# A change to a kernel

A Trainium2 kernel in Tile. Each change is traced through the code before it is run; then its result is given, and at the end why.

## The inputs

From the reference program:

~~~python
D_MODEL = 1024
BATCH = 1
SEQ = 256
DEPTH = 2
HEAD_DIM = 64
MEM_DIM = D_MODEL // 4
MEM_HEADS = MEM_DIM // HEAD_DIM
MEM_LEN = 256
FOX_DIM = D_MODEL - MEM_DIM
FOX_HEADS = FOX_DIM // HEAD_DIM
CONV_DIM = D_MODEL - MEM_DIM
CONV_WIDTH = 31
Q_BLOCK = 128
D_FF = ((8 * D_MODEL // 3 + 127) // 128) * 128
N_EXPERTS = 8
TOP_K = 2
EXPERT_FF = 7 * D_MODEL // 2
EXPERT_BLOCK = 128
N_FOX = (DEPTH + 1) // 2
N_CONV = DEPTH // 2
EPS = 1e-6
NEG_INF = -1e30
DEPTH_2 = 1
CHUNK = 64
N_DIFF_HEADS = 4
N_SB_HEADS = 8
DIFF_WIDTH = N_DIFF_HEADS * 2 * HEAD_DIM
SB_WIDTH = N_SB_HEADS * HEAD_DIM
MIX_WIDTH = DIFF_WIDTH + SB_WIDTH
IN_WIDTH = 3 * MIX_WIDTH
D_FF_2 = 4 * D_MODEL
ROPE_THETA = 10000.0
NORM_EPS = 1e-6
N_MOD = 6
_drawn_inputs = setup_inputs
def setup_inputs(seed=0):
    out = dict(first_inputs(seed))
    for name, value in second_inputs(seed + 1).items():
        if name != "x":
            out[name + "_2"] = value
    return out
def setup_inputs(seed=0):
    import zlib
    import numpy as np
    out = dict(_drawn_inputs(seed))
    spreads = {}
    factors = {'norm_mix': 3.631,
     'norm_mem': 8.0,
     'g_mq': 8.0,
     'g_mk': 8.0,
     'fox_g_q': 8.0,
     'fox_g_k': 7.895,
     'conv_b_in': 3.987,
     'conv_dw_b': 3.052,
     'conv_ln_g': 4.541,
     'conv_ln_b': 5.178,
     'ada_b_2': 3.416,
     'mix_norm_g_2': 8.0,
     'lambda_q1_2': 8.0,
     'lambda_k1_2': 8.0,
     'lambda_k2_2': 8.0,
     'diff_subln_g_2': 158.892,
     'ffn_norm_g_2': 18.603,
     'final_norm_g_2': 23.795}
    for name, (base, spread) in spreads.items():
        noise = np.random.default_rng([zlib.crc32(name.encode()), seed]).standard_normal(out[name].shape)
        drawn = base * np.exp(spread * noise) if base else spread * noise
        out[name] = __import__('jax').numpy.asarray(drawn.astype(out[name].dtype))
    for name, factor in factors.items():
        out[name] = (out[name] * factor).astype(out[name].dtype)
    return out
~~~

## The kernel

This version passes the check below. Parts that the changes do not touch are left out, as marked.

~~~python
import math
from contextlib import ExitStack
import numpy as np
import concourse.bass as bass
import concourse.tile as tile
from concourse import mybir
from concourse._compat import with_exitstack
F32 = mybir.dt.float32
F32R = mybir.dt.float32r
BF = mybir.dt.bfloat16
I32 = mybir.dt.int32
U32 = mybir.dt.uint32
# ... lines 13 to 19 left out
T = 256
# ... lines 21 to 29 left out
class Ring:
    def __init__(self, slots):
        self.slots = list(slots)
    def alloc(self, shape, dtype, name):
        pool, tag = s = self.slots.pop(0)
        self.slots.append(s)
# ... lines 36 to 44 left out
class Stream:
    def __init__(self, nc, specs, raw, hi, lo, ahead):
        self.nc, self.specs = nc, specs
        self.raw, self.hi, self.lo, self.ahead = raw, hi, lo, ahead
        self.tiles = {}
        self.units = [(i, a) for i, s in enumerate(specs) for a in range(0, s.a, s.na)]
# ... lines 51 to 56 left out
    def issue(self, n=None):
        while self.nd < (len(self.specs) if n is None else n):
# ... lines 59 to 63 left out
            s = self.specs[self.nd]
            t = self.raw.alloc([128, s.a, s.b], F32, "wraw")
            self.rowner[self.raw.last] = self.nd
            for src, c0, c1 in s.parts:
                self.nc.sync.dma_start(t[:, :, c0:c1], src)
            self.tiles[self.nd] = t
            self.nd += 1
    def prep(self):
# ... lines 72 to 74 left out
        s = self.specs[i]
# ... lines 76 to 78 left out
        nc.scalar.activation(h, r, AF.Copy)
# ... lines 80 to 84 left out
        self.npr += 1
        if a + s.na >= s.a:
            del self.tiles[i]
            self.freed = i + 1
            self.issue()
    def run_ahead(self, n=None):
        lim = min(self.ndone + (self.ahead if n is None else n), len(self.units))
        while self.npr < lim and all(self.owner.get(r.slots[0], -1) < self.ndone for r in (self.hi, self.lo)):
            self.prep()
    def take(self, n):
        while self.npr < self.nt + n:
            self.prep()
        u = [self.pairs.pop(self.nt + j) for j in range(n)]
        self.nt += n
        return u
    def grow(self, pool, n):
        self.hi.add([(pool, f"h{i}") for i in range(n)])
        self.lo.add([(pool, f"l{i}") for i in range(n)])
    def shrink(self, pool):
        self.hi.drop(pool)
        self.lo.drop(pool)
    def clear_of(self, pool):
        assert all(self.owner.get((pool, t), -1) < self.ndone for t in
                   [f"{a}{i}" for a in "hl" for i in range(8)])
    def done(self, n):
        self.ndone += n
        self.run_ahead()
def two_blocks(tc, A, out, stop=None):
    nc = tc.nc
    top = ExitStack()
    const = top.enter_context(tc.tile_pool(name="const", bufs=1))
    keep = top.enter_context(tc.tile_pool(name="keep", bufs=1))
    ringA = top.enter_context(tc.tile_pool(name="ringA", bufs=1))
    hlA = top.enter_context(tc.tile_pool(name="hlA", bufs=1))
    psp = top.enter_context(tc.tile_pool(name="psp", bufs=1, space=PSUM))
    dram = top.enter_context(tc.tile_pool(name="dram", bufs=1, space=DRAM))
    top.enter_context(tc.manual_schedule())
    def bank(i, shape=(128, 512)):
        return psp.tile(list(shape), F32, name=f"b{i}", tag=f"b{i}", bufs=1)
    V, S, G, PE = nc.vector, nc.scalar, nc.gpsimd, nc.tensor
    def col(w, c0, n):
        v = w.rearrange("(k p) n -> p k n", p=128)
        if n == 512:
            return [Spec([(v[:, k:k + 4, c0:c0 + n], 0, n)], 4, n, 2) for k in (0, 4)]
        if n == 256:
            return [Spec([(v[:, :, c0:c0 + n], 0, n)], 8, n, 4)]
        return [Spec([(v[:, k:k + 4, c0:c0 + n], 0, n)], 4, n, 2) for k in (0, 4)]
    def rows(w, r0, n):
        return [Spec([(w[r:r + 256, :].rearrange("(c p) n -> p c n", p=128), 0, D)], 2, D, 1)
                for r in range(r0, r0 + n, 256)]
    def blocks(n):
        return [(c, min(512, n - c)) for c in range(0, n, 512)]
    specs = []
    fw = A["fox_w_in"][0]
    for c0, n in ((2304, 268), (0, 512), (512, 512), (1024, 512), (1536, 512), (2048, 256)):
        specs += col(fw, c0, n)
    specs += col(A["w_mem_kv"][0], 0, 512)
    specs += rows(A["fox_w_out"][0], 0, D)
    def ffn_blocks(width):
        b = blocks(width)
        return b[-1:] + b[:-1] if b[-1][1] < 512 else b
    def ffn_specs(gs, down, width):
        r, prev = [], None
        for c0, n in ffn_blocks(width):
            for g in gs:
                r += col(g, c0, n)
            if prev is not None:
                r += rows(down, *prev)
            prev = (c0, n)
        return r + rows(down, *prev)
    specs += ffn_specs((A["ffn_w_gate"][0], A["ffn_w_up"][0]), A["ffn_w_down"][0], FFN_W)
    cw = A["conv_w_in"][0]
    cv = cw.rearrange("(k p) n -> p k n", p=128)
    specs += col(A["w_mem_kv"][1], 0, 512)
    for c in range(6):
        if c == MQ_AT:
            specs += col(cw, 1536, 256)
        specs.append(Spec([(cv[:, :, c * 128:c * 128 + 128], 0, 128),
                           (cv[:, :, 768 + c * 128:768 + c * 128 + 128], 128, 256)], 8, 256, 4))
    co = A["conv_w_out"][0]
    specs += rows(co, 768, 256) + rows(co, 0, 768)
    prev = None
    for e in range(NE):
        for c0, n in blocks(EXP_W):
            specs += col(A["moe_w_gate"][0, e], c0, n) + col(A["moe_w_up"][0, e], c0, n)
            if prev is not None:
                specs += rows(*prev)
            prev = (A["moe_w_down"][0, e], c0, n)
    specs += rows(*prev)
    moe_end = len(specs)
    for c0 in (1536, 2048, 2560, 0, 512, 1024):
        specs += col(A["w_in_2"][0], c0, 512)
    specs += rows(A["w_out_2"][0], 512, 512) + rows(A["w_out_2"][0], 0, 512)
    specs += ffn_specs((A["w_ff1_2"][0],), A["w_ff2_2"][0], FF2_W)
    slotsA = [(ringA, f"r{i}") for i in range(4)]
    raw = Ring(slotsA)
    W = Stream(nc, specs, raw, Ring([(hlA, f"h{i}") for i in range(5)]),
               Ring([(hlA, f"l{i}") for i in range(5)]), 4)
    x_in = A["x"][0].rearrange("(b p) d -> b p d", p=128)
    h = keep.tile([128, 2, D], F32, name="h")
    growp = top.enter_context(tc.tile_pool(name="grow", bufs=2))
    def pool(es, name, bufs, side=None):
        return es.enter_context(tc.tile_pool(name=name, bufs=bufs, side=side, reuse_waits="tile"))
    def grow_load(ap, eng=None):
        g = growp.tile([128, D], F32, name="grow")
        (eng or nc.sync).dma_start(g, ap[None, :].to_broadcast([128, D]))
        return g
    nc.sync.dma_start(h[:, 0], x_in[0])
    gmix0 = grow_load(A["norm_mix"][0])
    W.issue(1)
# ... lines 195 to 202 left out
    causal = const.tile([128, 128], BF, name="causal")
    V.tensor_scalar(causal, jp, 0.0, NEG, op0=OP.is_gt, op1=OP.mult)
# ... lines 205 to 241 left out
    def param_columns():
        b = bank(7)
        PE.transpose(b[:, 0:NR], prm, ident[0:NR, 0:NR])
        S.activation(P, b[:, 0:NR], AF.Copy)
# ... lines 246 to 261 left out
        S.activation(dst, src, AF.Square, accum_out=ss)
# ... lines 263 to 267 left out
    def split(src, hi_, lo_):
        S.activation(hi_, src, AF.Copy)
        V.tensor_tensor(lo_, src, hi_.bitcast(F32), op=OP.subtract)
    def turn(src, n, th, tl, k0, tb, banks):
        for g in range(0, n, 4):
            m = min(4, n - g)
            b = bank(banks[(g // 4) % len(banks)])
            for j in range(m):
                PE.transpose(b[:, j * 128:j * 128 + 128], src[:, (g + j) * 128:(g + j) * 128 + 128], ident)
            v = b.rearrange("p (j t) -> p j t", t=128)[:, 0:m]
            sl = slice(tb * 128, tb * 128 + 128)
            split(v, th[:, k0 + g:k0 + g + m, sl], tl[:, k0 + g:k0 + g + m, sl])
    def mm3(o, xh, xl, wh, wl, first, last):
        PE.matmul(o, xh, wh, start=first, stop=False)
        PE.matmul(o, xl, wh, start=False, stop=False)
        PE.matmul(o, xh, wl, start=False, stop=last)
    def gemm_col(o, xt, n, tbs=(0, 1), outer=False):
        th, tl = xt
        nu = 8 // (4 if n == 256 else 2)
        na = 8 // nu
        def one(u, i, tb):
            wh, wl = u
            for kk in range(na):
                k = i * na + kk
                mm3(o[tb], th[:, k, tb * 128:tb * 128 + 128], tl[:, k, tb * 128:tb * 128 + 128],
                    wh[:, kk, :], wl[:, kk, :], k == 0, k == 7)
        if outer:
            us = W.take(nu)
            for tb in tbs:
                for i, u in enumerate(us):
                    one(u, i, tb)
                    if tb == tbs[-1]:
                        W.done(1)
                    yield
        else:
            for i in range(nu):
                u = W.take(1)[0]
                for tb in tbs:
                    one(u, i, tb)
                    if tb == tbs[-1]:
                        W.done(1)
                    yield
    def gemm_row(o, ht, chunks, first, last, outer=False, tbs=(0, 1)):
# ... lines 311 to 319 left out
        if outer:
            us = W.take(nch)
            for tb in tbs:
                for i, u in enumerate(us):
# ... lines 324 to 326 left out
                    yield
        else:
            for i in range(nch):
                u = W.take(1)[0]
                for tb in tbs:
# ... lines 332 to 334 left out
                    yield
    def run(g):
        for _ in g:
            pass
    class Bg:
        def __init__(self, g=None):
            self.g = g
        def pump(self, n=1):
            for _ in range(n):
                if self.g is None:
                    return
                try:
                    next(self.g)
                except StopIteration:
                    self.g = None
        def finish(self):
            while self.g is not None:
                self.pump()
# ... lines 353 to 355 left out
    def new_xt():
        return (xtp[0].tile([128, 8, T], F32R, name="xth"), xtp[0].tile([128, 8, T], F32R, name="xtl"))
# ... lines 358 to 362 left out
    def norm_turn(src, grow, xt, tb, banks):
        turn(norm_only(src, grow), 8, xt[0], xt[1], 0, tb, banks)
    def heads_stats(pss, nh):
        ss = work.tile([128, 16], F32, name="ssh")
        for i, ps in enumerate(pss):
            sq = work.tile([128, 512], F32, name="sq")
            S.activation(sq[:, 0:nh * 64], ps, AF.Square)
            V.reduce_sum(ss[:, i * nh:i * nh + nh], sq[:, 0:nh * 64].rearrange("p (h d) -> p h d", d=64),
                         axis=AX.X)
        return rstd(ss[:, 0:len(pss) * nh], len(pss) * nh, 64)
    def heads_apply(ps, r, nh, dst):
        V.tensor_tensor(dst, ps.rearrange("p (h d) -> p h d", d=64),
                        r[:, :, None].to_broadcast([128, nh, 64]), op=OP.mult)
    def run_with(g, hooks):
        i = 0
        for _ in g:
            i += 1
            if i in hooks:
                hooks[i]()
    def heads_turn(src, w, nh, gain, dst, tb, b):
        for j in range(nh):
            PE.transpose(b[0:w, j * 128:j * 128 + 128], src[:, j, 0:w], ident)
        S.activation(dst[0:w, :, tb * 128:tb * 128 + 128],
                     b[0:w].rearrange("p (j t) -> p j t", t=128)[:, 0:nh], AF.Copy, scale=gain)
    def soft_head(ap, qT, kT, vv, kd, hq, causal_mask, Lb, O, oc, vcol, rinv, ri, vw=64,
                  copy=None):
        n0 = 128 if causal_mask is not None else 256
        L = bank(Lb)
        PE.matmul(L[:, 0:n0], qT[0:kd, hq, 0:128], kT[0:kd, hq, 0:n0], start=True,
                  stop=causal_mask is None)
        if causal_mask is not None:
            PE.matmul(L[:, 0:128], identb, causal_mask, start=False, stop=True)
        PE.matmul(L[:, n0:n0 + 256], qT[0:kd, hq, 128:256], kT[0:kd, hq, 0:256], start=True,
                  stop=causal_mask is None)
        if causal_mask is not None:
            PE.matmul(L[:, n0 + 128:n0 + 256], identb, causal_mask, start=False, stop=True)
        cell = {}
        def stats():
            mx = work.tile([128, 2], F32, name="mx", bufs=3)
            V.reduce_max(mx[:, 0:1], L[:, 0:n0], axis=AX.X, negate=True)
            V.reduce_max(mx[:, 1:2], L[:, n0:n0 + 256], axis=AX.X, negate=True)
            p = cell["p"] = ap.tile([128, 512], F32, name="p", bufs=3)
            S.activation(p[:, 0:n0], L[:, 0:n0], AF.Exp, bias=mx[:, 0:1], accum_out=rinv[:, 0, ri:ri + 1])
            S.activation(p[:, n0:n0 + 256], L[:, n0:n0 + 256], AF.Exp, bias=mx[:, 1:2],
                         accum_out=rinv[:, 1, ri:ri + 1])
            return second
        def second():
            nb = n0 // 128 + 2
            b = L
            for j in range(nb):
                PE.transpose(b[:, j * 128:j * 128 + 128], cell["p"][:, j * 128:j * 128 + 128], ident)
            pT = ap.tile([128, 512], F32, name="pT")
            (copy or V.tensor_copy)(pT[:, 0:nb * 128], b[:, 0:nb * 128])
            def third():
                n = n0 // 128
# ... lines 418 to 424 stand in the diff
    def o_norm(ap, O, rinv, h0, nh, tb, w=64):
        n = nh * w
        V.reciprocal(rinv[:, tb, h0:h0 + nh], rinv[:, tb, h0:h0 + nh])
        o = ap.tile([128, 512], F32, name="on")
        V.tensor_tensor(o[:, 0:n].rearrange("p (h d) -> p h d", d=w),
                        O[tb][:, 0:n].rearrange("p (h d) -> p h d", d=w),
                        rinv[:, tb, h0:h0 + nh, None].to_broadcast([128, nh, w]), op=OP.mult)
        return o
    def mem_load(i, m):
        g = grow_load(A["norm_mem"][i])
        for tb in range(2):
            nc.sync.dma_start(m[:, tb], A["mem"][0, tb * 128:tb * 128 + 128])
        return g, [m[:, 0], m[:, 1]]
    def mem_norm(gr):
        r = []
        for m in gr[1]:
            ss = work.tile([128, 1], F32, name="ss", bufs=4)
            x = scr.tile([128, D], F32, name="xn")
            S.activation(x, m, AF.Square, accum_out=ss)
            r.append(rstd(ss, 1, D))
        for m, q in zip(gr[1], r):
            V.scalar_tensor_tensor(m, m, q, gr[0], op0=OP.mult, op1=OP.mult)
        return gr[1]
    def mem_kv(i, o, mkT, mv, ap, Tb):
        r = heads_stats([o[tb][:, 0:256] for tb in range(2)], 4)
        for tb in range(2):
            S.activation(mv[:, tb], o[tb][:, 256:512], AF.Copy)
        def apply():
            kn = [ap.tile([128, 4, 64], F32, name="kn") for tb in range(2)]
            for tb in range(2):
                heads_apply(o[tb][:, 0:256], r[:, 4 * tb:4 * tb + 4], 4, kn[tb])
            def fin():
                for tb in range(2):
                    heads_turn(kn[tb], 64, 4, pc(f"gmk{i}", n=64), mkT, tb, bank(Tb[tb]))
            return fin
        return apply
    def mq_heads(i, o, mqT, ap, Tb):
        r = heads_stats(o, 4)
        def apply():
            qn = [ap.tile([128, 4, 64], F32, name="kn") for tb in range(2)]
            for tb in range(2):
                heads_apply(o[tb], r[:, 4 * tb:4 * tb + 4], 4, qn[tb])
            def fin():
                for tb in range(2):
                    heads_turn(qn[tb], 64, 4, gsc[0:64, 1 + i:2 + i], mqT, tb, bank(Tb[tb]))
            return fin
        return apply
    def pipeline(jobs, lag, after={}):
# ... lines 473 to 491 stand in the diff
    ap = pool(ph, "att", 2)
    a1 = pool(ph, "att1", 1)
    u0 = new_xt()
# ... lines 495 to 502 stand in the diff
    mqT = a1.tile([64, 4, T], F32, name="mqT")
    mkT = a1.tile([64, 4, T], F32, name="mkT")
    mv = a1.tile([128, 2, 256], F32, name="mv")
    dwr = [ap.tile([128, 512], F32, name="p", bufs=3) for i in range(2)]
    for i in range(2):
        nc.sync.dma_start(dwr[i][0:31, 0:384], A["conv_dw"][0, :, i * 384:i * 384 + 384])
    cs = a1.tile([128, 2, 12], F32, name="cs")
    ncs = a1.tile([128, 2, 12], F32, name="ncs")
    rinv = op_.tile([128, 2, 16], F32, name="rinv", bufs=1)
    lf = a1.tile([128, 2, 12], F32, name="lf")
    lt = a1.tile([128, 2, 12], F32, name="lt")
    o = [bank(4), bank(5)]
    g = gemm_col([o[0][:, 0:268], o[1][:, 0:268]], u0, 268, outer=True)
    for i in range(4):
        next(g)
    turn(xn1, 8, u0[0], u0[1], 0, 1, [2, 3])
    run(g)
    for tb in range(2):
        V.tensor_tensor(lf[:, tb], o[tb][:, 0:12], bfx, op=OP.add)
    st_ = {}
    st_["mq"] = mq_heads(0, [o[tb][:, 12:268] for tb in range(2)], mqT, ap, (6, 7))
    V.scalar_tensor_tensor(lt, lf, -1.0, lf, op0=OP.mult, op1=OP.max)
    S.activation(lt, lt, AF.Exp, scale=-1.0)
    S.activation(lt, lt, AF.Ln, bias=onec)
    def forget():
        V.scalar_tensor_tensor(lf, lf, 0.0, lt, op0=OP.min, op1=OP.subtract)
# ... lines 529 to 541 stand in the diff
        V.tensor_copy(cs, cb[:, 0:24].rearrange("p (b h) -> p b h", b=2))
        V.tensor_scalar(ncs, cs, -1.0, None, op0=OP.mult)
    o = [bank(2), bank(3)]
    run_with(gemm_col(o, u0, 512), {2: forget, 3: columns, 7: cumulate})
    def qk_block(o, qh, kh):
        nh = qh[1] + kh[1]
        r = heads_stats(o, 8)
        qas = []
        for tb in range(2):
            qa = ap.tile([128, 8, 66], F32, name="qa")
            G.memset(qa[:, :, 64:66], 1.0)
            if qh[1]:
                G.tensor_copy(qa[:, 0:qh[1], 65], cs[:, tb, qh[0]:qh[0] + qh[1]])
            if kh[1]:
                G.tensor_copy(qa[:, qh[1]:nh, 64], ncs[:, tb, kh[0]:kh[0] + kh[1]])
            qas.append(qa)
# ... lines 558 to 568 stand in the diff
                        heads_turn(qa[:, g:g + 4], 66, 4, P[0:66, R["fgk"]:R["fgk"] + 1],
                                   kT[:, kh[0] + g - qh[1]:kh[0] + g - qh[1] + 4], tb, b)
        return apply, fin
    ap_, fin = qk_block(o, (0, 8), (0, 0))
    o = [bank(0), bank(1)]
    run_with(gemm_col(o, u0, 512), {1: lambda: st_["mq"](), 4: ap_, 8: fin})
    ap_, fin = qk_block(o, (8, 4), (0, 4))
    mx_ = mem_norm(mld)
    mT = new_xt()
    o = [bank(2), bank(3)]
    def turn_mem0(tb):
        turn(mx_[tb], 8, mT[0], mT[1], 0, tb, [4, 5])
    run_with(gemm_col(o, u0, 512), {4: ap_, 6: lambda: turn_mem0(0), 8: fin})
    ap_, fin = qk_block(o, (0, 0), (4, 8))
    OO = {}
    oT = []
    acc0 = [[], []]
    def bg0():
        ob = [bank(0), bank(1)]
        yield from gemm_col(ob, u0, 512)
        for tb in range(2):
            S.activation(vN[:, tb, 0:512], ob[tb], AF.Copy)
        obs = [bank(6)[:, 0:256], bank(7)[:, 0:256]]
        yield from gemm_col(obs, u0, 256)
        yield
        for tb in range(2):
            S.activation(vN[:, tb, 512:768], obs[tb], AF.Copy)
        ob = [bank(0), bank(1)]
        yield from gemm_col(ob, mT, 512)
        yield
        f = mem_kv(0, ob, mkT, mv, ap, (6, 7))
        yield
        f = f()
# ... lines 602 to 608 stand in the diff
        acc0[1] += [bank(6), bank(7)]
        yield from gemm_row(acc0, oT[0], [0, 1, 2, 3], True, False, outer=True)
    bg = Bg(bg0())
    bg.pump(3)
    turn_mem0(1)
    ap_()
    bg.pump(2)
    def O_of(half):
        if half not in OO:
# ... lines 618 to 649 stand in the diff
                            acc[tb][n], op=OP.add)
    def out_proj(xt, order, add, norm, turned, acc, bks, more=0):
        es = ExitStack()
        if more:
            hlB = pool(es, "hlB", 1, "right")
            W.grow(hlB, more)
        g = gemm_row(acc, xt, order, False, True, outer=True)
        for i in range(len(order)):
            next(g)
        if more:
            W.shrink(hlB)
        add(acc, 0)
        x0 = norm(0)
        for i in range(min(5, len(order))):
            next(g)
        turned(x0, 0, bks[0:2])
        run(g)
        if more:
            W.clear_of(hlB)
        es.close()
        add(acc, 1)
        x1 = norm(1)
        return lambda: turned(x1, 1, bks[2:4])
    def dump():
        for tb in range(2):
            nc.sync.dma_start(out[0, tb * 128:tb * 128 + 128], h[:, tb])
        lv.close()
        top.close()
# ... lines 678 to 685 stand in the diff
                  lambda x, tb, bk: turn(x, 8, z0[0], z0[1], 0, tb, bk), acc0, (2, 3, 4, 5))
    po.close()
    if stop == "fox":
        t1()
        return dump()
    def ffn(xt, width, gated, t1, finish, tick=lambda: None, free=lambda b: None, near_end=lambda: None):
        with ExitStack() as es:
            fp = pool(es, "ffn", 2)
            acc = [[bank(4), bank(5)], [bank(6), bank(7)]]
            prev = None
            rot = 0
            bl = ffn_blocks(width)
            def ticked(g):
                for _ in g:
                    tick()
            for fi, (c0, n) in enumerate(bl):
                gv = [bank(rot)[:, 0:n], bank(rot + 1)[:, 0:n]]
                g = gemm_col(gv, xt, n, outer=fi == 0)
                if fi == 0:
                    for i in range(2 if n == 256 else 4):
                        next(g)
                    t1()
                ticked(g)
                hn = [fp.tile([128, 512], F32, name=f"sg{tb}") for tb in range(2)]
                for tb in range(2):
                    S.activation(hn[tb][:, 0:n], gv[tb], AF.Silu if gated else AF.Relu)
                if gated:
                    r2 = (rot + 2) % 4
                    gv = [bank(r2)[:, 0:n], bank(r2 + 1)[:, 0:n]]
                    ticked(gemm_col(gv, xt, n))
                for tb in range(2):
                    V.tensor_tensor(hn[tb][:, 0:n], gv[tb], hn[tb][:, 0:n], op=OP.mult)
                free(rot if gated else 2)
                if prev is not None:
                    ticked(gemm_row(acc, prev[0], list(range(prev[1] // 128)), prev[2], False))
                ht = (fp.tile([128, 4, T], F32R, name="hth"), fp.tile([128, 4, T], F32R, name="htl"))
                for tb in range(2):
                    turn(hn[tb], n // 128, ht[0], ht[1], 0, tb, [(rot if gated else 2) + tb])
                prev = (ht, n, fi == 0)
                rot = (rot + 2) % 4 if gated else 0
            near_end()
            g = gemm_row(acc, prev[0], list(range(prev[1] // 128)), False, True, outer=True)
            for i in range(prev[1] // 128):
                next(g)
            finish(acc, 0)
            run(g)
            finish(acc, 1)
    colsA = const.tile([128, 48], F32, name="colsA")
    ad = ExitStack()
    adp = pool(ad, "ada", 2)
# ... lines 736 to 745 left out
    def ada():
        for j in range(12):
            m = adp.tile([128, 512], F32, name="adm", bufs=3)
            for k in range(8):
                t = ada_t[2 * j + k // 4][:, k % 4]
                if k == 0:
                    S.activation(m, t, AF.Copy, scale=cs2[:, 0:1])
# ... lines 753 to 759 left out
                yield
    def ada_sum(bk):
# ... lines 762 to 765 left out
        for j in js:
            m = ada_acc.pop(j)
# ... lines 768 to 774 left out
    u1 = new_xt()
# ... lines 776 to 781 left out
    def adtick():
        nt_[0] += 1
        for _ in range(2 if nt_[0] % 8 == 0 else 1):
            if len(ada_acc) < 3:
                adg.pump(1)
# ... lines 787 to 789 left out
    def adfree(bk):
        ada_sum(bk)
        left[0] -= 1
        if left[0] == 0:
# ... lines 794 to 802 left out
            S.activation(gr, b[0:8, 0:256].rearrange("p (a b) -> p a b", a=2), AF.Copy)
            for i in range(2):
                nc.sync.dma_start(gd[8 * i:8 * i + 8], gr[:, i])
    def turn_mem():
        nonlocal gmix1
        m1_["t"] = new_xt()
        for tb in range(2):
            turn(m1_["x"][tb], 8, m1_["t"][0], m1_["t"][1], 0, tb, [2 * tb, 2 * tb + 1])
# ... lines 811 to 813 left out
    if stop == "ffn":
        for tb in range(2):
            turn(xs[tb], 8, u1[0], u1[1], 0, tb, [0, 1])
# ... lines 817 to 820 left out
    mkT = cp.tile([64, 4, T], F32, name="mkT")
    mqT = cp.tile([64, 4, T], F32, name="mqT")
    mv = cp.tile([128, 2, 256], F32, name="mv")
    rinv = cp.tile([128, 2, 4], F32, name="rinv")
    om = [bank(4), bank(5)]
    run_with(gemm_col(om, m1_["t"], 512), {3: lambda: turn(xs[0], 8, u1[0], u1[1], 0, 0, [2, 3])})
    turn(xs[1], 8, u1[0], u1[1], 0, 1, [2, 3])
# ... lines 828 to 832 left out
    def diagonals(c):
        diag[c] = []
        for w in range(PT[c]):
            d = ap.tile([128, 128], F32, name="dh", bufs=33)
            S.activation(d, ident, AF.Copy, scale=dwc[:, c, w:w + 1])
            diag[c].append(d)
            yield
    def pe_taps(c):
        b = tapb
        for w, d in enumerate(diag.pop(c)):
            if w % 4 == 3:
                yield
            PE.matmul(b[:, c % 2 * T:c % 2 * T + T], d, uT[:, c, w:w + T], start=w == 0, stop=w == PT[c] - 1)
        return b
    def dve_taps(c):
        v2 = ap.tile([128, T], F32, name="v2")
        for w in range(PT[c], 31):
# ... lines 850 to 857 left out
            yield
        V.tensor_tensor(vT[:, c], vT[:, c], v2, op=OP.add)
    mix = new_xt()
    ob4 = bank(4)
    O = [ob4[:, 0:256], ob4[:, 256:512]]
    jobs = [(lambda i=i: soft_head(ap, mqT, mkT, mv, 64, i, None, 5 + i % 3, O, i * 64, i * 64, rinv, i,
                                   copy=lambda o, x: S.activation(o, x, AF.Copy)))
# ... lines 865 to 867 left out
    def conv_in(c, tick):
        b = bank(1 + c % 2)
        us = W.take(2)
        for half in range(2):
            cc = slice(half * 128, half * 128 + 128)
            ob = b[:, half * T:half * T + T]
            for i, (wh, wl) in enumerate(us):
                for kk in range(4):
                    k = i * 4 + kk
                    PE.matmul(ob, wh[:, kk, cc], th[:, k], start=k == 0, stop=False)
                    PE.matmul(ob, wh[:, kk, cc], tl[:, k], start=False, stop=False)
                    PE.matmul(ob, wl[:, kk, cc], th[:, k], start=False, stop=k == 7)
# ... lines 880 to 888 left out
    conv_in(0, lambda: dg.pump(3))
    later = mem_kv(1, om, mkT, mv, ap, (7, 4))
    for c in range(6):
# ... lines 892 to 895 left out
        def tick():
            dg.pump(3)
            dt.pump(3)
            heads.pump(1)
        if c + 1 == MQ_AT:
            o = [bank(5), bank(6)]
            for _ in gemm_col([o[0][:, 0:256], o[1][:, 0:256]], u1, 256):
                dt.pump(2)
        if c < 5:
            conv_in(c + 1, tick)
        if c + 1 == MQ_AT:
            later()
            later = mq_heads(1, [o[tb][:, 0:256] for tb in range(2)], mqT, ap, (7, 0))
# ... lines 909 to 911 left out
        if c == MQ_AT:
            later()
            mean = bank(0)
            heads = Bg(pipeline(jobs, 2))
        for _ in pe_taps(c):
            heads.pump(1)
            dt.pump(2)
# ... lines 919 to 923 left out
        if c == 4:
            heads.finish()
            on = []
            for tb in range(2):
                on.append(o_norm(ap, O, rinv, 0, 4, tb))
                dt.pump(3)
            for tb in range(2):
                turn(on[tb], 2, mix[0], mix[1], 6, tb, [5 + tb])
# ... lines 932 to 935 left out
    og.pump(2)
    PE.matmul(mean[:, 0:T], ones, vT[:, 5], start=False, stop=True)
    og.pump(1)
# ... lines 939 to 951 left out
    for tb in range(2):
# ... lines 953 to 968 left out
    zT = new_xt()
# ... lines 970 to 979 left out
    out_proj(mix, [0, 1, 2, 3, 4, 5], residual, lambda tb: norm_only(h[:, tb], gffn1, zN[:, tb]),
             lambda x, tb, bk: turn(x, 8, zT[0], zT[1], 0, tb, bk), accc, (0, 1, 2, 3), 3)()
# ... lines 982 to 994 left out
    for tb in range(2):
# ... lines 996 to 999 left out
    for tb in range(2):
# ... lines 1001 to 1008 left out
    for tb in range(2):
        V.tensor_scalar(sel[:, tb], iota[:, 0:8], mxf[:, tb, 0:1], None, op0=OP.is_equal)
        V.tensor_scalar(oh2[:, tb], iota[:, 0:8], mxf[:, tb, 1:2], None, op0=OP.is_equal)
    for tb in range(2):
# ... lines 1013 to 1025 left out
    if NC:
        ringC = pool(rb, "ringC", 1, "right")
        W.raw.add([(ringC, f"r{i}") for i in range(NC)])
        W.until_pool.append(ringC)
        W.issue()
    def gather(e, base):
        xe = (mp.tile([128, 8, 128], F32R, name="xeh"), mp.tile([128, 8, 128], F32R, name="xel"))
        p = mp.tile([128, 2, 128], F32, name="oneh")
        for tb in range(2):
# ... lines 1035 to 1044 left out
        for tb in range(2):
            PE.transpose(b[:, tb * 128:tb * 128 + 128], p[:, tb], ident)
        pt = mp.tile([128, 256], F32, name="ptok")
        S.activation(pt, b[:, 0:256], AF.Copy)
        return xe, pt
    def combine(e, acc, pt):
        y = scr.tile([128, D], F32, name="xn")
        for n in range(2):
            S.activation(y[:, n * 512:n * 512 + 512], acc[n], AF.Copy)
        i = 0
        for tb in range(2):
# ... lines 1056 to 1061 left out
    def overflow():
        cnt = m1.tile([128, 8], F32, name="cnt")
        b = bank(0)
        for tb in range(2):
# ... lines 1066 to 1075 left out
        with tc.If(most > 128):
            for e in range(NE):
                xe, pt = gather(e, 128)
                acc = [bank(4), bank(5)]
                for fi, (c0, n) in enumerate(blocks(EXP_W)):
                    gu = []
                    for gi, nm in enumerate(("moe_w_gate", "moe_w_up")):
                        ob = bank(gi)
                        v = A[nm][0, e].rearrange("(k p) n -> p k n", p=128)
                        for k in range(0, 8, 2):
                            w = wt2()
                            nc.sync.dma_start(w, v[:, k:k + 2, c0:c0 + n])
                            for kk in range(2):
                                for part in range(2):
                                    PE.matmul(ob, xe[part][:, k + kk].bitcast(F32), w[:, kk],
                                              start=k + kk + part == 0, stop=k + kk + part == 8)
                        gu.append(ob)
# ... lines 1093 to 1096 left out
                    turn(sg, 4, ht[0], ht[1], 0, 0, [2])
                    for c in range(4):
                        w = wt2()
                        nc.sync.dma_start(w, A["moe_w_down"][0, e, c0 + c * 128:c0 + c * 128 + 128].rearrange(
# ... lines 1101 to 1111 left out
    for e in range(NE):
        xe = xes[e][0]
        for fi, (c0, n) in enumerate(bl):
            rot = 2 * ((e * len(bl) + fi) % 2)
            gb, ub = bank(rot), bank(rot + 1)
            run(gemm_col([gb], xe, n, tbs=(0,)))
            sg = mp.tile([128, 512], F32, name="sg")
            S.activation(sg, gb, AF.Silu)
            run(gemm_col([ub], xe, n, tbs=(0,)))
            V.tensor_tensor(sg, ub, sg, op=OP.mult)
            if prev is not None:
                pe_, pacc, pht, pfi = prev
                run(gemm_row([pacc], pht, list(range(4)), pfi == 0, pfi == len(bl) - 1, tbs=(0,)))
                if pfi == len(bl) - 1:
                    combine(pe_, pacc, xes.pop(pe_)[1])
# ... lines 1127 to 1129 left out
            turn(sg, 4, ht[0], ht[1], 0, 0, [rot])
# ... lines 1131 to 1134 left out
    run(gemm_row([pacc], pht, list(range(4)), False, True, tbs=(0,)))
    combine(pe_, pacc, xes.pop(pe_)[1])
# ... lines 1137 to 1142 left out
    for i, nm in enumerate(("mixg", "ffng")):
# ... lines 1144 to 1167 left out
    u2 = new_xt()
    xn0 = mod_norm(0)
    xn1 = mod_norm(1)
    mod_turn(0, xn0, u2, 0, [0, 1])
# ... lines 1172 to 1175 left out
    for i, nm in enumerate(("lambda_q1_2", "lambda_k1_2", "lambda_q2_2", "lambda_k2_2")):
# ... lines 1177 to 1202 left out
    def plain(o, tb, dst, scale):
        q = ap.tile([128, 512], F32, name="nat")
        S.activation(q, o, AF.Copy, scale=scale)
        def fin(bks):
            for g in range(2):
                heads_turn(q.rearrange("p (h d) -> p h d", d=64)[:, g * 4:g * 4 + 4], 64, 4, 1.0,
                           dst[:, g * 4:g * 4 + 4], tb, bank(bks[g]))
        return fin
    o = [bank(4), bank(5)]
    g = gemm_col(o, u2, 512, outer=True)
    for i in range(4):
        next(g)
    mod_turn(0, xn1, u2, 1, [2, 3])
    run(g)
    lq = [plain(o[tb], tb, sqT, 0.125) for tb in range(2)]
    o = [bank(2), bank(3)]
    run_with(gemm_col(o, u2, 512), {3: lambda: lq[0]([6, 7]), 5: lambda: lq[1]([6, 7])})
    lk = [plain(o[tb], tb, skT, 1.0) for tb in range(2)]
    o = [bank(0), bank(1)]
    run_with(gemm_col(o, u2, 512), {3: lambda: lk[0]([6, 7]), 5: lambda: lk[1]([6, 7])})
    for tb in range(2):
        S.activation(sv[:, tb], o[tb], AF.Copy)
    def rotate(i, ob):
        for tb in range(2):
            pv = ob[tb].rearrange("p (h d) -> p h d", d=64)
# ... lines 1228 to 1235 left out
            yield
    def turn_diff(i, dst, bk):
        for tb in range(2):
            for g in range(2):
                heads_turn(dqk[i][:, tb].rearrange("p (h d) -> p h d", d=64)[:, g * 4:g * 4 + 4], 64, 4,
                           0.125 if i == 0 else 1.0, dst[:, g * 4:g * 4 + 4], tb, bank(bk[g]))
                yield
    dT = [None, None]
    def bg2():
        obq = [bank(6), bank(7)]
        yield from gemm_col(obq, u2, 512)
        ob = [bank(0), bank(1)]
        g = gemm_col(ob, u2, 512)
        next(g)
        yield
        r = rotate(0, obq)
        for _ in range(2):
            next(g)
            next(r)
            yield
        yield from g
        yield
        yield from rotate(1, ob)
        for i, nm in enumerate(("qa", "ka")):
            dT[i] = sp_.tile([64, 8, T], F32, name=nm, bufs=1)
            yield from turn_diff(i, dT[i], (0, 1))
    bg = Bg(bg2())
    mix2 = new_xt()
    O = []
    for g in range(2):
        Z, A1 = [], []
        for i in range(4):
# ... lines 1268 to 1274 left out
            Z.append(z)
            bg.pump(1)
# ... lines 1277 to 1279 left out
            A1.append(t)
        SPt = []
        for i in range(4):
# ... lines 1283 to 1285 left out
            SPt.append(s_)
            bg.pump(1)
        for i in range(4):
# ... lines 1289 to 1292 left out
            bg.pump(1)
            S.activation(A1[i], z[:, 0:384], AF.Exp)
        if g == 0:
            O = [bank(6), bank(7)]
        for i in range(4):
            hh = 4 * g + i
            c = slice(hh * 64, hh * 64 + 64)
            PE.matmul(O[0][:, c], A1[i][:, 0:128], sv[:, 0, c], start=True, stop=True)
            PE.matmul(O[1][:, c], A1[i][:, 128:256], sv[:, 0, c], start=True, stop=False)
            PE.matmul(O[1][:, c], A1[i][:, 256:384], sv[:, 1, c], start=False, stop=True)
    bg.finish()
    os_ = [ap.tile([128, 512], F32, name="on") for tb in range(2)]
    for tb in range(2):
        S.activation(os_[tb], O[tb], AF.Copy)
    acc2 = [[], []]
    sbg = []
    def bg3():
        ob = [bank(0), bank(1)]
        yield from gemm_col(ob, u2, 512)
        yield
        for tb in range(2):
            S.activation(dv[:, tb], ob[tb], AF.Copy)
            yield
        acc2[0] = [bank(0), bank(1)]
        g = gemm_row(acc2, mix2, [4, 5, 6, 7], True, False, outer=True)
        sbg.append(g)
        for _ in range(4):
            next(g)
            yield
    bg = Bg(bg3())
    O2 = []
    def diff_job(hh):
        ps_, Ls = [], []
        def first():
            for m in range(2):
# ... lines 1328 to 1333 left out
                Ls.append(L)
        def stats():
            sm = work.tile([128, 2, 2], F32, name="sm2", bufs=3)
            for m in range(2):
# ... lines 1338 to 1344 left out
                ps_.append(p)
# ... lines 1346 to 1368 left out
    for i in range(6):
        if i < 4:
            dj[i][0]()
            bg.pump(1)
            sms[i] = dj[i][1]()
        if i == 0:
            for tb in range(2):
                bg.pump(1)
                turn(os_[tb], 4, mix2[0], mix2[1], 4, tb, [6 + tb])
            O2 += [bank(6), bank(7)]
        bg.pump(1)
        if 0 <= i - 1 < 4:
            dj[i - 1][2](sms[i - 1])
            bg.pump(1)
            wts[i - 1] = dj[i - 1][3]()
            bg.pump(1)
        if 0 <= i - 2 < 4:
            dj[i - 2][4](wts[i - 2])
            bg.pump(1)
    bg.finish()
    acc2[1] = [bank(2), bank(3)]
    od = []
    for tb in range(2):
# ... lines 1392 to 1395 left out
        od.append(rstd(ss[:, 0:4], 4, 128))
    for tb in range(2):
        o_ = ap.tile([128, 512], F32, name="on")
        ov = o_.rearrange("p (h d) -> p h d", d=128)
        V.tensor_tensor(ov, O2[tb].rearrange("p (h d) -> p h d", d=128),
                        od[tb][:, :, None].to_broadcast([128, 4, 128]), op=OP.mult)
        V.tensor_tensor(ov, ov, subg[:, None, :].to_broadcast([128, 4, 128]), op=OP.mult)
        od[tb] = o_
    run(sbg[0])
    for tb in range(2):
        turn(od[tb], 4, mix2[0], mix2[1], 0, tb, [4 + tb])
# ... lines 1407 to 1428 left out
    f2 = new_xt()
# ... lines 1430 to 1452 left out
_INS = ['x', 'mem', 'norm_mix', 'norm_mem', 'norm_ffn', 'w_mem_kv', 'g_mq', 'g_mk', 'fox_w_in', 'fox_b_f',
# ... lines 1454 to 1458 left out
def kernel(**inputs):
# ... lines 1460 to 1462 left out
    from concourse import mybir as _mybir
    from concourse.bass_utils import run_bass_kernel_spmd as _run
# ... lines 1465 to 1476 left out
~~~

## The check

Each version is built for the chip and then run in the instruction-level simulator with its race detector on. The run must end, and the outputs must be finite and agree with the reference within bounds. A version can fail by a data race, a semaphore race, a deadlock, NaN or inf, wrong values, a read of memory that it has not written, or a refusal by the build. The simulator fills memory that was never written with NaN and refuses most reads of bytes that still belong to an earlier tile. Tile gives a tile its slot at its first write; tiles of one tag take their slots in the order in which the code first writes them, while other ready work may be reordered; a deadlock over slots is found when the kernel is built. The race detector takes semaphore waits and drains, with what follows from them, as order. Queue order serves between TensorE's matmuls and transposes, except in the row-tile case below; on another engine it does not order a compute instruction's write after an earlier compute instruction's read, whatever the distance. It also counts as data races, when nothing orders them, two engines on one PSUM bank and 32-partition quadrant, reads included; two matmuls from different row tiles of one tiling mode into one bank and quadrant; and two Pool instructions in which different Q7 cores both read or both write the same 16 partitions, the cores being counted from each operand's start partition. A wait on an engine's compute instruction covers its earlier compute instructions. Most reads of SBUF or PSUM bytes last written under another tensor's name are refused, padding included.

## Change 1, to the kernel above

~~~diff
--- before.py
+++ after.py
@@ -418,7 +418,7 @@
                 for tb, js in ((0, range(n)), (1, range(n, n + 2))):
                     js = list(js)
                     for i, j in enumerate(js):
-                        PE.matmul(O[tb][:, oc:oc + vw], pT[:, j * 128:j * 128 + 128],
+                        PE.matmul((O() if callable(O) else O)[tb][:, oc:oc + vw], pT[:, j * 128:j * 128 + 128],
                                   vv[:, j - js[0], vcol:vcol + vw], start=i == 0, stop=i == len(js) - 1)
             return third
         return stats
@@ -473,19 +473,19 @@
         q2, q3 = [], []
         n = len(jobs)
         for i in range(n + lag + 1):
+            if 0 <= i - lag < n:
+                q3.append(q2.pop(0)())
+            if 0 <= i - lag - 1 < n:
+                q3.pop(0)()
+                if i - lag - 1 in after:
+                    after[i - lag - 1]()
             if i < n:
                 st = jobs[i]()
                 yield
                 q2.append(st())
+            else:
                 yield
-            if 0 <= i - lag < n:
-                q3.append(q2.pop(0)())
-                yield
-            if 0 <= i - lag - 1 < n:
-                q3.pop(0)()
-                if i - lag - 1 in after:
-                    after[i - lag - 1]()
-                yield
+            yield
     po = ExitStack()
     op_ = pool(po, "atto", 2)
     ph = ExitStack()
@@ -495,8 +495,8 @@
     mld = mem_load(0, a1.tile([128, 2, D], F32, name="memn"))
     xn0 = norm_only(h[:, 0], gmix0)
     W.run_ahead(2)
+    turn(xn0, 8, u0[0], u0[1], 0, 0, [0, 1])
     xn1 = norm_only(h[:, 1], gmix0)
-    turn(xn0, 8, u0[0], u0[1], 0, 0, [0, 1])
     qT = a1.tile([66, 12, T], F32, name="qT")
     kT = a1.tile([66, 12, T], F32, name="kT")
     vN = a1.tile([128, 2, 768], F32, name="vN")
@@ -529,13 +529,13 @@
         st_["mq"] = st_["mq"]()
     def columns():
         param_columns()
-        b = bank(5)
+        b = bank(6)
         for c in range(6):
             PE.transpose(b[:, c * 32:c * 32 + 31], dwr[c // 3][0:31, c % 3 * 128:c % 3 * 128 + 128],
                          ident[0:31, 0:31])
         S.activation(dwc, b[:, 0:192].rearrange("p (c w) -> p c w", w=32)[:, :, 0:31], AF.Copy)
     def cumulate():
-        cb = bank(4)
+        cb = bank(7)
         PE.matmul(cb[:, 0:12], utri, lf[:, 0], start=True, stop=True)
         PE.matmul(cb[:, 12:24], ones, lf[:, 0], start=True, stop=False)
         PE.matmul(cb[:, 12:24], utri, lf[:, 1], start=False, stop=True)
@@ -558,11 +558,11 @@
         def apply():
             for tb in range(2):
                 heads_apply(o[tb], r[:, 8 * tb:8 * tb + 8], 8, qas[tb][:, :, 0:64])
-        def fin():
+        def fin(bks=(6, 7)):
             for tb in range(2):
                 qa = qas[tb]
                 for g in range(0, nh, 4):
-                    b = bank(6 + (g // 4) % 2)
+                    b = bank(bks[(g // 4) % 2])
                     if g < qh[1]:
                         heads_turn(qa[:, g:g + 4], 66, 4, gsc[0:66, 0:1], qT[:, qh[0] + g:qh[0] + g + 4], tb, b)
                     else:
@@ -602,7 +602,7 @@
         yield
         yield
         f()
-        while len(oT) < 3:
+        while not oT:
             yield
         yield
         acc0[0] += [bank(0), bank(1)]
@@ -618,32 +618,33 @@
             OO[half] = [bank(4), bank(5)]
         return OO[half]
     def fox_job(i):
-        return lambda: soft_head(ap, qT, kT, vN, 66, i, causal, 2 + i % 2, O_of(i // 8), (i % 8) * 64,
+        return lambda: soft_head(ap, qT, kT, vN, 66, i, causal, 2 + i % 2, lambda: O_of(i // 8), (i % 8) * 64,
                                  i * 64, rinv, i)
     def mem_job(i):
-        return lambda: soft_head(ap, mqT, mkT, mv, 64, i, None, 2 + i % 2, O_of(1), (4 + i) * 64,
+        return lambda: soft_head(ap, mqT, mkT, mv, 64, i, None, 2 + i % 2, lambda: O_of(1), (4 + i) * 64,
                                  i * 64, rinv, 12 + i)
     jobs = [fox_job(i) for i in range(12)] + [mem_job(i) for i in range(4)]
     j1 = jobs[1]
     def with_turns():
         x = j1()
-        fin()
+        fin((4, 5))
         return x
     jobs[1] = with_turns
     on = {}
     def half0():
         for tb in range(2):
             on[tb] = o_norm(op_, OO[0], rinv, 0, 8, tb)
-    def half0_turn(tb):
-        if tb == 0:
-            oT.append(new_xt())
-        turn(on[tb], 4, oT[0][0], oT[0][1], 0, tb, [6 + tb])
-        oT.append(tb)
-    for i, _ in enumerate(pipeline(jobs, 1, {7: half0, 9: lambda: half0_turn(0), 10: lambda: half0_turn(1)})):
-        if i % 4 in (0, 2):
+    def half0_turn():
+        oT.append(new_xt())
+        for tb in range(2):
+            turn(on[tb], 4, oT[0][0], oT[0][1], 0, tb, [6 + tb])
+    for i, _ in enumerate(pipeline(jobs, 1, {7: half0, 8: half0_turn})):
+        if i % 2 == 0 or i // 2 % 3 != 2 or i >= 24:
             bg.pump(1)
+    oT = oT[0]
+    for tb in range(2):
+        on[tb] = o_norm(op_, OO[1], rinv, 8, 8, tb)
     bg.finish()
-    oT = oT[0]
     def residual(acc, tb):
         for n in range(2):
             V.tensor_tensor(h[:, tb, n * 512:n * 512 + 512], h[:, tb, n * 512:n * 512 + 512],
@@ -678,8 +679,6 @@
     ph.close()
     z0 = new_xt()
     gffn0 = grow_load(A["norm_ffn"][0])
-    for tb in range(2):
-        on[tb] = o_norm(op_, OO[1], rinv, 8, 8, tb)
     for tb in range(2):
         turn(on[tb], 4, oT[0], oT[1], 4, tb, [2 + tb])
     t1 = out_proj(oT, [4, 5, 6, 7], residual, lambda tb: norm_only(h[:, tb], gffn0),
~~~

### Trace

1. Hunks.
- H1, `third`: `O` may be a callable, resolved when the PV matmuls are written.
- H2, `pipeline`: each trip becomes second(i-lag), third(i-lag-1), `after`, first(i), yield, stats(i), yield. Every trip has two yields.
- H3: `turn(xn0, ...)` moves above `xn1 = norm_only(...)`.
- H4: `columns` moves from b5 to b6, `cumulate` from b4 to b7.
- H5: `fin` takes `bks`, default (6, 7).
- H6: bg0 waits on `not oT`.
- H7: `O_of` is lazy. `fin((4, 5))`. `half0_turn` does both tb at `after[8]`. New pump rule. o_norm of `OO[1]` comes before `bg.finish()`.
- H8: the old o_norm of `OO[1]` is removed.

2. Bank model. Every `bank(i)` call makes a new tile of tag `b{i}` with bufs=1. A new tile takes the slot at its first write and needs the earlier tile's accessors finished. A deadlock needs an access to an older tile written after the first write of a newer one.

3. H2 with lag 1, fox jobs, L in bank `2 + i % 2`.
- Trip 0: first(0) on b2, stats(0).
- Trip 1: second(0) transposes into L0, then first(1) on b3, stats(1).
- Trip 2: second(1), third(0), first(2). The new b2 comes after L0's last read, the pT copy in trip 1.
- Last trips: trip 16 runs second(15) and third(14). Trip 17 runs third(15).
- `q2` holds second(i-1) at trip i, appended in trip i-1, so no pop finds it empty.
- pT (bufs 2): pT(i-1) is written just before third(i-2) reads pT(i-2). Two are live, and pT(i-3) was read a trip earlier.
- p (bufs 3): at most two are live.

4. H2 with lag 2, the conv layer: n=4, banks `5 + i % 3` give 5, 6, 7, 5. L0's second runs in trip 2 and first(3) in trip 3, so b5 is free. The generator now has 7×2 = 14 yields against 8+4+4 = 16 before, so it ends earlier.
- The pumps come from `pe_taps` and `tick`, and `heads.finish()` at c==4 precedes o_norm.
- `O` there is `ob4`. Its first write, third(0), moves to after yield 6, from after yield 10 or so. `om[0]`, the earlier b4 tile, is last read in the apply of `mem_kv`, before `heads` is created.
- `later` uses (7, 4) in its fin. Some of the lines calling it (909-911 among them) are left out. The printed `later()` at `c == MQ_AT` precedes the creation of `heads`, and the jobs need mkT from that fin before any pump, so the earlier start stays behind it.

5. H3. xn0 is turned, then xn1 is made. This shortens xn0's life and only changes the order of issue. u0's tb=0 columns are written before `gemm_col` reads them.

6. H4. The hooks run in the order forget (2), columns (3), cumulate (7), inside the gemm on b2/b3.
- `forget` runs the mq apply, the last read of b4/b5.
- The mq fin uses (6, 7) later, at hook 1 of the next gemm.
- `columns`: `param_columns` makes a b7 tile, read by the copy into P, then b6 is written and read by the dwc copy.
- `cumulate` makes a new b7 after the P copy, and cb is read into cs at once.
- Each tile is finished before the next one of its tag. The accumulation flags are unchanged.

7. H5/H7, `fin((4, 5))` in trip 1. It writes kT heads 4..11 through new b4/b5 tiles, and kT head 4 is first read in trip 4. Does it collide with O? `O_of(0)` is now first called in third(0), trip 2, after these tiles have been copied out. The last earlier use of b4/b5, `turn_mem0(1)`, is complete in program order. The first write of O, in `third(0)`, closes this question. The late-binding `i` is a parameter of `fox_job`, so it is fixed per job.

8. `OO[1]`. third(8) runs in trip 10 and makes new b4/b5. `half0` runs in trip 9 after third(7), so OO[0] is read first. rinv columns 0..7 are written by stats(7) in trip 7. The final o_norm needs rinv 8..15 and third(15), and both precede it.

9. Pump count. Yield 2t follows first(t) and always pumps. Yield 2t+1 pumps unless t%3==2 with index < 24, which skips t=2, 5, 8, 11. bg0's yields, by pump number:
- gemm 512: 8 yields, pumps 1-8. Pumps 1-5 happen before the pipeline.
- Pump 9 copies `vN[:, tb, 0:512]`. The 256 gemm gives 4 yields, pumps 9-12, then the bare yield is 13.
- Pump 14 copies vN 512:768. The mem gemm gives 14-21, then the yield is 22.
- Pump 23 runs `mem_kv`, 24 runs apply, 25 is a yield, 26 runs fin on (6, 7).

Mapping to trips: t0 6,7; t1 8,9; t2 10; t3 11,12; t4 13,14; t5 15; t6 16,17; t7 18,19; t8 20; t9 21,22; t10 23,24; t11 25; t12 26,27.

10. vN. third(0) at the start of trip 2 reads `vN[:, j, 0:64]`. Pump 9 falls at yield 3, the end of trip 1, so the copy is written just before. Columns 512 and up are first read by third(8) in trip 10 and are written in trip 4. mv is written at pump 23, before third(12) in trip 14.

11. mkT. It is written only by the fin `f()` at pump 26. Job 12 is `mem_job(0)`. In trip 12 the order is second(11), third(10), `st = jobs[12]()`, then yield 24. So `PE.matmul(L[:, 0:n0], qT[0:kd, hq, 0:128], kT[0:kd, hq, 0:n0], ...)` with kT=mkT is written before the pump at yield 24.
- Pumps through yield 23: indices 0..23 are 24 yields, less 4 skipped (5, 11, 17, 23), which gives 20. Adding 5 gives pump 25.
- bg0 recount: `yield from gemm(mT)` 14-21; `yield` 22; `f = mem_kv` then `yield` 23; `f = f()`, then the first of two yields 24; the second yield 25; `f()` runs in pump 26.
- Line 601 `f = f()` is followed directly by line 602 `yield`, so nothing hidden lies between.
- Does the 512 gemm yield 8 times? nu = 8//2 = 4, times 2 tb gives 8, agreeing with the hooks at 8. For 256, nu = 2 gives 4.
- `bg.pump(3)` plus `bg.pump(2)` gives 5.

So `f()` is written one pump after first(12). The matmul for job 12 reads mkT head 0 before any write to that tile. The later write is ordered after the read, not before it.

12. Remaining places.
- `half0_turn` in trip 10 uses b6/b7 after obs was read at pump 14 and before the mem fin's tiles.
- `new_xt()` there comes after pump 21, the last mT matmul, in trip 9, and u0's last read is at pump 12.
- acc0 starts after pump 26.
- The `on` tag (bufs 2) is reused after the trip 10 turns.
None of these fails.

13. Weighing. The early read of mkT in trip 12 holds on every schedule. The tile has no slot and no write at that point. The builder could refuse it, but the printed lines show a read of unwritten memory, or of an earlier tile's bytes. NaN would follow only if the read were allowed. The forecast is a read of unwritten memory.

Verdict before the run: it reads memory that it has not written, or goes out of bounds (chance of passing: 7 in 100).

### Result

The version read memory that it had not written, or went out of bounds.

~~~text
RuntimeError: Attempt to read data for sbuf tensor mkT_194 (id: 45) accessed memory that's uninitialized
~~~

## Trying a fix

Step 11 found this fault: `mkT_194` is the `mkT` tile that job 12 reads before pump 26 writes it. A repair can supply one more pump by yield 23. Admitting index 23 in the new pump rule does so and leaves the reordered pipeline intact.

~~~diff
--- before.py
+++ after.py
@@ -640,5 +640,5 @@
             turn(on[tb], 4, oT[0][0], oT[0][1], 0, tb, [6 + tb])
     for i, _ in enumerate(pipeline(jobs, 1, {7: half0, 8: half0_turn})):
-        if i % 2 == 0 or i // 2 % 3 != 2 or i >= 24:
+        if i % 2 == 0 or i // 2 % 3 != 2 or i >= 23:
             bg.pump(1)
     oT = oT[0]
~~~

Indices 0 to 23 now skip only 5, 11 and 17: 21 pumps plus 5 make 26, so `f()` fills all four heads of `mkT` at the end of trip 11, before `first(12)`. Its b6/b7 tiles follow the turns of trip 10, and `acc0` follows at pump 27. The chief risk is a bank or slot conflict in the reordered pipeline, or in left-out conv lines, that the first error hid; the printed orders show none. Chance of passing: 86 in 100.

The patched version passed the check.

The run confirms the pump count: with index 23 admitted, pump 26 falls before job 12 is traced and the check passes; the patched version was not run on a chip. The patch cures the fault. It gives up one skipped pump in trip 11 and leaves no pump to spare, since `f()` runs at the last yield before `first(12)`. The other hunks passed together; none was tested alone. The extra pump is not the only repair that the count allows: with one bare `yield` fewer between `f = f()` and `f()` in `bg0`, the 25 pumps would reach `f()` too; that was not run.

## Why change 1 failed

Dependent accesses to the same bytes keep the order in which they are traced, so a read traced before the first write of its tile has no write to wait for. In the original kernel 45 yields preceded job 12, and the old rule pumped at the 23 even indices among them. With the 5 earlier pumps that made 28, two more than `f()` needs.

On a chip (not run), job 12 would score against stale SBUF bytes and give a wrong head.

The trace in hindsight. Step 11 decided it, and the pump numbers and the trip table of step 9, on which it rests, recount correctly. Step 4 rested on left-out lines for when the conv layer calls `later`; the patched version passed with the new pipeline order there, but the run does not show those lines. Step 4 also took the `later()` at `c == MQ_AT` for the fin that fills `mkT`. The printed `later = mq_heads(...)` under `c + 1 == MQ_AT` has replaced it by then, so that call serves `mqT`; the printed `later()` just above that assignment is the one that belongs to `mem_kv`. Both precede the creation of `heads`, so the step's conclusion stands. The message settles step 13's doubt: the build accepted the kernel, and the simulator refused the read as uninitialized before NaN could spread. The trace named no second fault, and the run of the patched version showed none.

To carry over. When a change alters the yields of a pipelined or a background generator, or the rule that pumps the background one, count the pumps by hand. Check that the bytes of each tile made in the background are written before the first foreground read of them is traced.
